# A change to a kernel

A Trainium2 kernel in Tile. Each change is traced through the code before it is run; then its result is given, and at the end why.

## The inputs

From the reference program:

~~~python
D_MODEL = 1024
BATCH = 1
SEQ = 2048
DEPTH = 1
CTX_LEN = 256
GRID_W = 64
D_MIX = D_MODEL
D_CONV = D_MIX // 4
CONV_K = 31
D_SSM = D_MIX // 2
SSM_HEAD_DIM = 64
SSM_HEADS = D_SSM // SSM_HEAD_DIM
SSM_GROUPS = 2
SSM_STATE = 128
SSM_CONV_K = 4
SSM_CHUNK = 64
D_XBC = D_SSM + 2 * SSM_GROUPS * SSM_STATE
D_POOL = D_MIX - D_CONV - D_SSM
POOL_WINDOWS = (2, 4, 8, 16)
POOL_GROUP = D_POOL // len(POOL_WINDOWS)
D_FF = 2816
FFN_K = 3
IN_SPLITS = (D_CONV, 2 * D_CONV, 2 * D_CONV + D_SSM, 2 * D_CONV + D_SSM + D_XBC, 2 * D_CONV + D_SSM + D_XBC + 2 * SSM_HEADS)
IN_COLS = IN_SPLITS[-1] + D_POOL
N_MOD = 6
DEEPNORM_ALPHA = (2.0 * DEPTH) ** 0.25
DEEPNORM_BETA = (8.0 * DEPTH) ** -0.25
LN_EPS = 1e-5
RMS_EPS = 1e-5
DT_MIN = 1e-3
DT_MAX = 1e-1
kernel_name = 'hybrid_conv_ssd_pool_dit_block'
F32 = jnp.float32
~~~

The reference program's inputs, by name, type and shape:

~~~text
x: float32 [1, 2048, 1024]
c: float32 [1, 1024]
ctx: float32 [1, 256, 1024]
c_ctx: float32 [1024]
w_mod: float32 [1, 1024, 6144]
b_mod: float32 [1, 6144]
w_in: float32 [1, 1024, 2320]
conv_dw_w: float32 [1, 31, 256]
conv_dw_b: float32 [1, 256]
conv_ln_g: float32 [1, 256]
conv_ln_b: float32 [1, 256]
conv_pw_w: float32 [1, 256, 256]
conv_pw_b: float32 [1, 256]
ssm_conv_w: float32 [1, 2, 4, 1024]
ssm_conv_b: float32 [1, 2, 1024]
ssm_dt_bias: float32 [1, 2, 8]
ssm_A_log: float32 [1, 2, 8]
ssm_D: float32 [1, 2, 8]
ssm_norm_g: float32 [1, 512]
pool_w: float32 [1, 4, 64, 64]
pool_scale: float32 [1, 256]
w_out: float32 [1, 1024, 1024]
ln1_g: float32 [1, 1024]
ln1_b: float32 [1, 1024]
w_up: float32 [1, 1024, 5632]
ffn_dw_w: float32 [1, 3, 3, 2816]
ffn_dw_b: float32 [1, 2816]
w_down: float32 [1, 2816, 1024]
ln2_g: float32 [1, 1024]
ln2_b: float32 [1, 1024]
~~~

## The kernel

This version passes the check below. Parts that the changes do not touch are left out, as marked.

~~~python
from contextlib import ExitStack
import concourse.bass as bass
import concourse.tile as tile
from concourse import mybir
from concourse.masks import make_identity
F32 = mybir.dt.float32
F32R = mybir.dt.float32r
AL = mybir.AluOpType
AF = mybir.ActivationFunctionType
PSUM = bass.MemoryType.PSUM
P = 128
SEQ = 2048
# ... lines 13 to 15 left out
DSSM = 512
DFF = 2816
NF = DFF // P
CH = 512
NCH = SEQ // CH
NSUB = CH // P
HEADS = 8
TAPS = 31
# ... lines 24 to 26 left out
GW = 64
SB = 2
CUT = 704
YB = 3
LAG = TAPS // 2
COLS = [
    ("dw_w", 2 * TAPS), ("dw_b", 2), ("ln_g", 2), ("ln_b", 2), ("pw_b", 2),
    ("sc_w", 2 * 8 * 4), ("sc_b", 2 * 8), ("p_scale", 2), ("p_inv", 2),
# ... lines 35 to 42 left out
class Kern:
    def __init__(self, tc, t, scratch):
        self.tc, self.nc, self.t, self.s = tc, tc.nc, t, scratch
    def run(self):
        tc, t = self.tc, self.t
        with ExitStack() as es:
            self.cp = es.enter_context(tc.tile_pool(name="cp", bufs=1))
# ... lines 50 to 75 stand in the diff
            self.p3 = e3.enter_context(tc.tile_pool(name="p3", bufs=2, reuse_waits="tile"))
            for _ in self.mix(NCH - 1, cat):
                pass
            self.ffn_pre()
            hs = self.ffn_h2(NCH - 1)
            for c in reversed(range(1, NCH)):
# ... lines 82 to 88 stand in the diff
            e2.close()
            e1.close()
            self.pd = es.enter_context(tc.tile_pool(name="pd", bufs=1, side="right", reuse_waits="tile"))
            wd = []
            for f, _ in enumerate(self.ffn_up(0, hs)):
                if f % 2:
                    wd.append(self.down_w(0, f // 2))
            e3.close()
            eb.close()
            self.dn = es.enter_context(tc.tile_pool(name="dn", bufs=8, space=PSUM, reuse_waits="tile"))
# ... lines 99 to 104 stand in the diff
    def bank(self, pool, name):
        return pool.tile([P, 512], F32, tag="b", name=name)
    def col(self, n, i):
        return self.cols[:, COFF[n] + i : COFF[n] + i + 1]
    def split(self, src, hi, lo):
        nc = self.nc
        nc.scalar.activation(hi, src, AF.Copy)
        nc.gpsimd.tensor_tensor(lo, src, hi.bitcast(F32), AL.subtract)
    def load_w(self, src, name):
        w = self.wp.tile([P, 1024], F32, tag="wraw", name=f"wr_{name}")
        hi = self.wp.tile([P, 1024], F32R, tag="whi", name=f"wh_{name}", bufs=3)
        lo = self.wp.tile([P, 1024], F32R, tag="wlo", name=f"wl_{name}", bufs=3)
        self.nc.sync.dma_start(w.rearrange("p (k t) -> p k t", k=2) if len(src.shape) == 3 else w, src)
        self.split(w, hi, lo)
        return hi, lo
    def mm3(self, out, a, b, first, last):
        nc = self.nc
        nc.tensor.matmul(out, a[0], b[0], start=first, stop=False)
        nc.tensor.matmul(out, a[0], b[1], start=False, stop=False)
        nc.tensor.matmul(out, a[1], b[0], start=False, stop=last)
    def rstd(self, out, var, pool, n, name, scale=1.0, eps=LN_EPS, np_=P):
        nc = self.nc
        v = pool.tile([P, n], F32, tag=f"rv{n}", name=f"rv_{name}")[:np_]
        nc.vector.tensor_scalar(v, var, scale, eps, AL.mult, AL.add)
# ... lines 129 to 133 left out
        nc.vector.tensor_scalar(q, q, -0.5, 1.5, AL.mult, AL.add)
# ... lines 135 to 148 left out
    def ssd_consts(self):
# ... lines 150 to 164 left out
        nc.vector.tensor_scalar(self.Arow, self.Arow, -1.0, 0.0, AL.mult, AL.add)
        self.acol = {}
        self.state = [None, None]
    def mod_first(self):
# ... lines 169 to 173 left out
        with tc.tile_pool(name="pm", bufs=2) as pm:
            for q in range(2):
                js = slice(4 * q, 4 * q + 4)
                bank = self.bank(self.mm, f"mod{q}")
                acc = [pm.tile([P, 512], F32, tag=f"ma{m}", name=f"ma{q}_{m}", bufs=1) for m in range(2)]
                for k in range(KD):
                    w = pm.tile([P, 1024], F32, tag="wm", name=f"wm{q}_{k}", bufs=8)
                    nc.sync.dma_start(w, t["w_mod"][q, k])
                    nc.tensor.matmul(bank[0:2, :], self.scol[:, k, :], w[:, 512:1024], start=(k == 0), stop=(k == KD - 1))
                    for m in range(2):
                        sk = self.scol[:, k, m : m + 1]
                        if k == 0:
                            nc.vector.tensor_scalar(acc[m], w[:, 0:512], sk, 0.0, AL.mult, AL.add)
                        else:
                            nc.vector.scalar_tensor_tensor(acc[m], w[:, 0:512], sk, acc[m], AL.mult, AL.add)
                row = pm.tile([2, 512], F32, tag="mrow", name=f"mrow{q}")
                nc.scalar.activation(row, bank[0:2, :], AF.Copy)
                tp = self.bank(self.si, f"modT{q}")
                for j in range(4):
                    nc.tensor.transpose(tp[:, 2 * j : 2 * j + 2], row[:, j * P : (j + 1) * P], self.ident[0:2, 0:2])
                    for m in range(2):
                        o = 8 + 4 * j + 2 * m
                        nc.tensor.matmul(tp[:, o : o + 2], acc[m][:, j * P : (j + 1) * P], self.ones[:, 0:2], start=True, stop=True)
                bq = [bm[:, g, js].unsqueeze(2).to_broadcast([P, 4, 2]) for g in range(2)]
                nc.vector.tensor_tensor(mc[:, 0, js, :], tp[:, 8:24].rearrange("p (j m b) -> p j m b", m=2, b=2)[:, :, :, 0], bq[0], AL.add)
                nc.vector.scalar_tensor_tensor(mc[:, 1, js, :], tp[:, 0:8].rearrange("p (j m) -> p j m", m=2), 1.0, bq[1], AL.add, AL.add)
# ... lines 200 to 208 stand in the diff
                nc.vector.tensor_scalar(acc, w, sk, 0.0, AL.mult, AL.add)
            else:
                nc.vector.scalar_tensor_tensor(tot if k == KD - 1 else acc, w, sk, acc, AL.mult, AL.add)
        ps = self.bank(self.lo, f"modp{q}")
        for j in range(4):
            nc.tensor.matmul(ps[:, 2 * j : 2 * j + 2], tot[:, j * P : (j + 1) * P], self.ones[:, 0:2], start=True, stop=True)
        nc.vector.tensor_tensor(
            self.modc2[:, 4 * q : 4 * q + 4], ps[:, 0:8].rearrange("p (j m) -> p j m", m=2)[:, :, 0],
            self.cols[:, COFF["bmod"] + 16 + 4 * q : COFF["bmod"] + 20 + 4 * q], AL.add)
    def mod_finish(self):
        nc = self.nc
        s1 = self.modc2[:, 16:24]
        nc.vector.tensor_scalar(s1, s1, 1.0, 1.0, AL.mult, AL.add)
        g1 = self.cols[:, COFF["ln1_g"] : COFF["ln1_g"] + 8]
        b1 = self.cols[:, COFF["ln1_b"] : COFF["ln1_b"] + 8]
        nc.vector.tensor_tensor(self.h2s, s1, g1, AL.mult)
        nc.vector.tensor_tensor(self.h2b, s1, b1, AL.mult)
        nc.vector.tensor_tensor(self.h2b, self.h2b, self.modc2[:, 8:16], AL.add)
        self.g1a = self.cp.tile([P, 8], F32, name="g1a")
        nc.vector.tensor_scalar(self.g1a, self.modc2[:, 0:8], 1.0 / ALPHA, 0.0, AL.mult, AL.add)
        for r, o in ((1, 24),):
            tp = self.bank(self.mm, f"grT{r}")
            nc.tensor.transpose(tp[0:8, 0:P], self.modc2[:, o : o + 8], self.ident)
            gr = self.p1.tile([8, P], F32, tag="grow", name=f"grow{r}", bufs=1)
            nc.vector.tensor_copy(gr, tp[0:8, 0:P])
            nc.sync.dma_start(self.s[f"g{r + 1}"][0].rearrange("(a b) -> a b", b=P), gr)
    def make_h(self, src, n, m, name):
        nc, p1 = self.nc, self.p1
        hs = []
        for k in range(KD):
            x = self.pc.tile([P, 512], F32, tag="xr", name=f"x_{name}_{k}", bufs=3)
            nc.sync.dma_start(x[:, :n], src(k))
            hi = self.ph.tile([P, 512], F32R, tag="hhi", name=f"hhi_{name}_{k}", bufs=8)
            lo = self.ph.tile([P, 512], F32R, tag="hlo", name=f"hlo_{name}_{k}", bufs=8)
            nc.scalar.activation(x[:, :n], x[:, :n], AF.Identity, bias=self.modc[:, k, m : m + 1], scale=self.modc[:, 8 + k, m : m + 1])
            self.split(x[:, :n], hi[:, :n], lo[:, :n])
            hs.append((hi, lo))
        return hs
    def proj(self, w, hs, n, name, order=tuple(range(KD))):
        ps = self.bank(self.mm, f"ps_{name}")
# ... lines 249 to 252 left out
    def conv4(self, out, raw, lo, n, d, j, name):
        nc = self.nc
        acc = self.pc.tile([P, 515], F32, tag="cacc", name=f"ca_{name}", bufs=3)
# ... lines 256 to 264 left out
    def dt_path(self, hs, n, key, name):
        nc, sp = self.nc, self.sp
        ns = n // P
        ps = self.bank(self.mm, f"dt_{name}")
# ... lines 269 to 277 left out
            return (self.p1 if tag[2] == "_" else sp).tile([P, cols], F32, tag=tag, name=f"{tag}_{name}", bufs=bufs)
# ... lines 279 to 287 left out
        nc.scalar.activation(e, e, AF.Exp, scale=-1.0)
# ... lines 289 to 305 left out
        cps = self.bank(self.si, f"cum_{name}")
# ... lines 307 to 326 left out
        rows = self.p1.tile([32, 2, P], F32, tag="arows", name=f"ar_{name}", bufs=1)
        V.tensor_copy(rows[0:nh], cps[0:nh, 256:512].rearrange("p (d l) -> p d l", d=2))
        return rows
    def ssd_in(self, d, key, s, ui, off, want_y, name):
        nc, sp = self.nc, self.sp
        dt, cum, ex = self.acol[key]
        sl = slice(off, off + P)
        def hb(v):
            return v.unsqueeze(2).to_broadcast([P, 8, 64])
        def h3(v):
# ... lines 337 to 343 stand in the diff
            nc.scalar.activation(E, E, AF.Exp, scale=-1.0)
        bps = self.bank(self.si, f"bps_{name}")
        for g in range(2):
            nc.tensor.transpose(bps[:, g * P : (g + 1) * P], ui[4 + g][:, sl], self.ident)
# ... lines 348 to 357 stand in the diff
            r["E"] = E
# ... lines 359 to 370 stand in the diff
            r["C"] = [ui[6 + g][:, sl] for g in range(2)]
        r["btm"], r["xde"] = btm, xde
        return r
    def ssd_out(self, d, key, s, r, name):
        nc, sp = self.nc, self.sp
        dt, cum, ex = self.acol[key]
        def hb(v):
            return v.unsqueeze(2).to_broadcast([P, 8, 64])
        def h3(v):
            return v.rearrange("p (h e) -> p h e", h=8)
        st = self.state[d]
        sps = self.bank(self.so, f"st_{name}")
        for g in range(2):
            nc.tensor.matmul(sps[:, g * 256 : (g + 1) * 256], r["btm"][:, g * P : (g + 1) * P], r["xde"][:, g * 256 : (g + 1) * 256], start=True, stop=True)
        new = (sp if d else self.p1).tile([P, 512], F32, tag=f"state{d}", name=f"state_{name}")
        if st is None:
            nc.vector.tensor_copy(new, sps)
        else:
            nc.gpsimd.tensor_tensor(h3(new), h3(st), hb(ex[:, 1, d, s, :]), AL.mult)
            nc.vector.tensor_tensor(new, new, sps, AL.add)
        self.state[d] = new
        if "E" not in r:
            return None
# ... lines 394 to 400 stand in the diff
        for h in range(8):
            nc.tensor.matmul(yd[:, h * 64 : (h + 1) * 64], r["E"][:, h, :], r["xdt"][:, h * 64 : (h + 1) * 64], start=True, stop=True)
        nc.vector.tensor_tensor(y, y, yd, AL.add)
        return y
    def ctx_part(self):
        nc, t, p1 = self.nc, self.t, self.p1
        n = CTX
        hs = self.make_h(lambda k: t["ctxT"][k], n, 1, "ctx")
        uf = []
        for j in range(6):
            ps = self.proj(self.load_w(t["w_x"][j], f"cx{j}"), hs, n, f"cx{j}")
# ... lines 412 to 414 left out
            nc.scalar.activation(raw[:, 3 : 3 + n], ps[:, :n], AF.Copy)
            f = self.p1.tile([P, 512], F32, tag="uf", name=f"uf_cx{j}", bufs=8)
            self.conv4(f[:, :n], raw, 0, n, 0, j, f"cxf{j}")
            self.conv4(f[:, n : 2 * n], raw, 3, n, 1, j, f"cxb{j}")
            uf.append(f)
        self.dt_path(hs, n, "x", "ctx")
        for i in range(2):
            for d, s, o in ((0, i, i * P), (1, 1 - i, n + (1 - i) * P)):
                nm = f"c{d}_{i}"
                self.ssd_out(d, "x", s, self.ssd_in(d, "x", s, uf, o, False, nm), nm)
    def sweep1(self):
        nc, t, p1 = self.nc, self.t, self.p1
        wd = self.pc.tile([P, 512], F32, tag="xr", name="wd_raw", bufs=3)[:, 0:320].rearrange("p (k c) -> p k c", k=8)
        nc.sync.dma_start(wd, t["w_dt"])
        hi = p1.tile([P, 8, 40], F32R, name="wd_hi", bufs=1)
        lo = p1.tile([P, 8, 40], F32R, name="wd_lo", bufs=1)
        self.split(wd, hi, lo)
        self.wdt = (hi, lo)
        self.pw = self.sp.tile([P, 2, 256], F32, name="pw", bufs=1)
        nc.sync.dma_start(self.pw, t["conv_pw_w"].rearrange("(k p) c -> p k c", p=P))
        self.plw = self.sp.tile([P, 2, P], F32, name="plw", bufs=1)
        nc.sync.dma_start(self.plw, t["pool_w"])
        self.pedge = self.sp.tile([P, 2, 16], F32, name="pedge", bufs=1)
        nc.sync.dma_start(self.pedge, t["pool_edge"])
        self.ctx_part()
        self.hal = None
        zero = p1.tile([P, LAG], F32, name="zero", bufs=1)
        nc.gpsimd.memset(zero, 0.0)
# ... lines 443 to 464 stand in the diff
                nc.gpsimd.memset(raw[:, 0:3], 0.0)
            else:
                nc.gpsimd.tensor_copy(raw[:, 0:3], self.hal[:, j, :])
            nc.scalar.activation(raw[:, 3:515], ps, AF.Copy)
            if last:
# ... lines 470 to 472 left out
            f = self.p1.tile([P, 512], F32, tag="uf", name=f"uf{c}_{j}", bufs=8)
            self.conv4(f, raw, 0, n, 0, j, f"f{c}_{j}")
            uf[j] = f
            b = self.pc.tile([P, 515], F32, tag="ubc", name=f"ub{c}_{j}", bufs=2)
            i0 = 3 if c == 0 else 0
            m = 515 - i0 if last else 512 - i0
            self.conv4(b[:, :m], raw, i0, m, 1, j, f"b{c}_{j}")
# ... lines 480 to 516 stand in the diff
        for j in range(2):
# ... lines 518 to 523 stand in the diff
        for j in range(4):
            pz = self.proj(self.load_w(t["w_x"][14 + j], f"z{c}_{j}"), hs, n, f"z{c}_{j}")
# ... lines 526 to 531 stand in the diff
                nc.tensor.transpose(tp[:, j * P : (j + 1) * P], zt[j][:, i * P : (i + 1) * P], self.ident)
# ... lines 533 to 566 stand in the diff
                if k % 6 == 0:
                    yield
            accs.append(out)
        mv = self.lp.tile([P, 4, 2], F32, tag="cmv", name=f"cmv{c}")
        cv = []
        for q in (0, 2):
            tp = self.bank(self.lo, f"ct{c}_{q}")
            for s in range(2):
# ... lines 575 to 581 stand in the diff
                cv.append(x)
                st = self.lp.tile([P, 6], F32, tag="cst", name=f"cst{c}_{q}_{s}")
                nc.vector.bn_stats(st, x)
                nc.vector.bn_aggr(mv[:, q + s, :], st)
        rs = self.lp.tile([P, 4], F32, tag="crs", name=f"crs{c}")
        self.rstd(rs, mv[:, :, 1], self.lp, 4, f"c{c}")
        for s in range(4):
            nc.vector.tensor_scalar(cv[s], cv[s], mv[:, s, 0:1], rs[:, s : s + 1], AL.subtract, AL.mult)
        yield
        for j in range(2):
            bt = self.bank(self.lo, f"cb{c}_{j}")
            for s in range(4):
                nc.tensor.transpose(bt[:, s * P : (s + 1) * P], cv[s][:, j * P : (j + 1) * P], self.ident)
            nc.scalar.activation(accs[j], bt, AF.Silu, bias=self.col("ln_b", j), scale=self.col("ln_g", j))
        yield
        for m in range(2):
# ... lines 598 to 606 stand in the diff
        b = pb[:, j, :]
        s2 = cb.tile([P, 544], F32, tag="ps2", name=f"ps2_{c}_{j}", bufs=1)
        s4 = cb.tile([P, 544], F32, tag="ps4", name=f"ps4_{c}_{j}", bufs=1)
        def dbl(dst, src, i0, m, sh, p0=0):
            G.tensor_tensor(dst[p0:, i0 : i0 + m], src[p0:, i0 : i0 + m], src[p0:, i0 + sh : i0 + sh + m], AL.add)
        if j == 0:
            dbl(s2, b, 13, n + 2, 1)
            dbl(s4, s2, 13, n, 2, 64)
            parts = [(0, s2, 14), (64, s4, 13)]
        else:
            dbl(s2, b, 7, n + 14, 1)
            dbl(s4, s2, 7, n + 12, 2)
# ... lines 619 to 625 stand in the diff
                nc.vector.tensor_tensor(sm[pr, off : off + 8], sm[pr, off : off + 8], self.pedge[pr, j, 0:8], AL.mult)
            if c == NCH - 1:
                e = off + n - 8
                nc.vector.tensor_tensor(sm[pr, e : e + 8], sm[pr, e : e + 8], self.pedge[pr, j, 8:16], AL.mult)
# ... lines 630 to 636 stand in the diff
        self.nc.sync.dma_start(r, src.to_broadcast([P, n]))
# ... lines 638 to 651 stand in the diff
        for i in range(4):
            cat[2 + i] = (ybh[:, i, :], ybl[:, i, :])
# ... lines 654 to 662 stand in the diff
            yf = p2.tile([P, 512], F32, tag="yf", name=f"yfr{nm}", bufs=YB)
# ... lines 664 to 671 stand in the diff
            rs = p2.tile([P, 1], F32, tag="yrs", name=f"yrs{nm}")
            self.rstd(rs, sq, p2, 1, f"y{nm}", scale=1.0 / DSSM, eps=RMS_EPS)
            nc.vector.scalar_tensor_tensor(yf, yf, rs, self.ngr, AL.mult, AL.mult)
            tp = self.bank(self.lo, f"yt{nm}")
            for i in range(4):
                nc.tensor.transpose(tp[:, i * P : (i + 1) * P], yf[:, i * P : (i + 1) * P], self.ident)
            tp3 = tp.rearrange("p (i l) -> p i l", i=4)
            ts = slice(s * P, (s + 1) * P)
# ... lines 680 to 696 stand in the diff
            yield from self.mix_rows(c, cat)
    def mix_rows(self, c, cat):
        nc, t = self.nc, self.t
        cs = slice(c * CH, (c + 1) * CH)
        xs = self.mx.tile([P, 4, 1024], F32, tag="xt", name=f"xt{c}", bufs=1)
        def turn(f):
            tp = self.bank(self.lo, f"rT{c}_{f}")
            for i in range(4):
                nc.tensor.transpose(tp[:, i * P : (i + 1) * P], rt[f][:, i * P : (i + 1) * P], self.ident)
# ... lines 706 to 712 stand in the diff
            rt.append(x)
            if f:
                turn(f - 1)
            yield
        turn(7)
        for i in range(4):
            x = xs[:, i, :]
            mv, rs = self.ln_stat(x, self.lp, f"l1_{c}_{i}", LN_EPS / ALPHA ** 2)
            nc.vector.tensor_scalar(x, x, mv[:, 0:1], rs, AL.subtract, AL.mult)
            nc.sync.dma_start(self.s[f"x1n{c}"][i * P : (i + 1) * P, :], x)
        yield
        for f in range(8):
            tp = self.bank(self.lo, f"ht{c}_{f}")
            for i in range(4):
                nc.tensor.transpose(tp[:, i * P : (i + 1) * P], xs[:, i, f * P : (f + 1) * P], self.ident)
            h = self.lp.tile([P, 512], F32, tag="ctv", name=f"h2_{c}_{f}")
            nc.scalar.activation(h, tp, AF.Identity, bias=self.h2b[:, f : f + 1], scale=self.h2s[:, f : f + 1])
            nc.sync.dma_start(self.s[f"h2T{c}"][f], h)
            if f % 4 == 3:
                yield
# ... lines 733 to 742 left out
    def ffn_pre(self):
        nc, p3 = self.nc, self.p3
        self.gbuf = []
        for i in range(3):
            g = p3.tile([P, 12, 66], F32, name=f"gbuf{i}", bufs=1)
            nc.gpsimd.memset(g, 0.0)
            self.gbuf.append(g)
        self.gi = 0
    def ffn_rows(self):
# ... lines 752 to 755 left out
        for r in (self.agr, self.abr):
            nc.gpsimd.tensor_scalar(r, r, ALPHA, 0.0, AL.mult, AL.add)
        self.l2g = self.row(p4, t["ln_rows"][2:3, :], "l2g")
        self.l2b = self.row(p4, t["ln_rows"][3:4, :], "l2b")
    def ffn_h2(self, c):
        nc, p3 = self.nc, self.p3
        n = CH if c == NCH - 1 else CH + P
        hs = []
        for k in range(KD):
            h = p3.tile([P, CH + P], F32, tag="h2r", name=f"h2r{c}_{k}")
# ... lines 766 to 773 stand in the diff
    def ffn_up(self, c, hs):
        nc, t, p3 = self.nc, self.t, self.p3
        n = CH if c == NCH - 1 else CH + P
        v0 = P if c else 0
        spans = [(v0, n - v0)] if c else [(0, n // 2), (n // 2, n // 2)]
        for f in range(NF):
            G = self.gbuf[self.gi % 3]
            self.gi += 1
            if c < NCH - 1:
                car = p3.tile([P, 3, GW], F32, tag="car", name=f"car{c}_{f}", bufs=3)
                nc.sync.dma_start(car, self.s[f"gc{c + 1}"][f])
            w = self.load_w(t["w_up"][f, 0], f"ug{c}_{f}")
            ps = self.bank(self.mm, f"ug{c}_{f}")
            for k in range(KD):
                self.mm3(ps, [v[:, k * P : (k + 1) * P] for v in w], [v[:, 0:CH] for v in hs[k]], k == 0, k == KD - 1)
            nc.scalar.activation(G[:, 1:9, 1:65], ps.rearrange("p (r w) -> p r w", w=GW), AF.Copy)
            if c < NCH - 1:
# ... lines 791 to 793 left out
            accf = p3.tile([P, CH + P], F32, tag="fg", name=f"fg{c}_{f}")
            wc = [self.col("f_w", f * 9 + i) for i in range(9)]
            for o, m in spans:
                r0, nr = 1 + o // GW, m // GW
                acc = self.bank(self.cv, f"fa{c}_{f}_{o}")[:, :m].rearrange("p (r w) -> p r w", w=GW)
                nc.scalar.activation(acc, G[:, r0 : r0 + nr, 1:65], AF.Identity, bias=self.col("f_b", f), scale=wc[4])
                for i in range(9):
                    if i != 4:
                        dr, dc = r0 - 1 + i // 3, i % 3
                        nc.vector.scalar_tensor_tensor(acc, G[:, dr : dr + nr, dc : dc + GW], wc[i], acc, AL.mult, AL.add)
                nc.scalar.activation(accf[:, o - v0 : o - v0 + m], acc.rearrange("p r w -> p (r w)"), AF.Gelu_apprx_tanh)
            w = self.load_w(t["w_up"][f, 1], f"uv{c}_{f}")
            g = p3.tile([P, CH + P], F32, tag="g", name=f"g{c}_{f}", bufs=3)
            for o, m in spans:
                ps = self.bank(self.mm, f"uv{c}_{f}_{o}")[:, :m]
# ... lines 809 to 815 left out
    def down_w(self, hf, kp):
        nc = self.nc
        w = self.wp.tile([P, 1024], F32, tag="wraw", name=f"wr_d{hf}_{kp}")
        hi = self.pd.tile([P, 1024], F32R, tag="dh", name=f"dh{hf}_{kp}", bufs=NF // 2)
        lo = self.pd.tile([P, 1024], F32R, tag="dl", name=f"dl{hf}_{kp}", bufs=NF // 2)
# ... lines 821 to 823 left out
    def ffn_down(self, wd):
        nc, p4 = self.nc, self.p4
        part = {}
        for hf in range(2):
            hsl = slice(hf * 512, (hf + 1) * 512)
            for c in reversed(range(NCH)):
                end = hf == 1 and c == 0
                acc = [self.bank(self.dn, f"d{c}_{hf}_{i}") for i in range(4)]
# ... lines 832 to 853 left out
                for i in range(4):
                    if hf == 0:
                        m = part[c, i] = p4.tile([P, 512], F32, tag="part", name=f"fm{c}_{i}", bufs=16)
                        nc.vector.tensor_tensor(m, acc[i], self.g2r[:, hsl], AL.mult)
                    else:
                        r = rs[i]
                        nc.vector.tensor_tensor(r[:, 0:512], r[:, 0:512], part[c, i], AL.add)
                        m = p4.tile([P, 512], F32, tag="fm", name=f"fn{c}_{i}")
                        nc.vector.tensor_tensor(m, acc[i], self.g2r[:, hsl], AL.mult)
                        (nc.gpsimd if end else nc.vector).tensor_tensor(r[:, hsl], r[:, hsl], m, AL.add)
# ... lines 864 to 867 left out
    def res_row(self, c, i):
# ... lines 869 to 872 left out
        nc.vector.tensor_tensor(r, r, self.abr, AL.add)
        return r
    def finish_row(self, c, i, r):
        nc, t = self.nc, self.t
        mv, rsd = self.ln_stat(r, self.lp, f"l2_{c}_{i}")
        r0 = c * CH + i * P
        if c > 0:
            nc.vector.scalar_tensor_tensor(r, r, mv[:, 0:1], self.l2g, AL.subtract, AL.mult)
            nc.vector.scalar_tensor_tensor(r, r, rsd, self.l2b, AL.mult, AL.add)
        else:
            nb = self.lp.tile([P, 1], F32, tag="lnb", name=f"nb{c}_{i}")
            nc.vector.scalar_tensor_tensor(nb, mv[:, 0:1], -1.0, rsd, AL.mult, AL.mult)
            nc.scalar.activation(r, r, AF.Identity, bias=nb, scale=rsd)
            for e, a, b in ((nc.vector, 0, CUT), (nc.gpsimd, CUT, 1024)):
                e.tensor_tensor(r[:, a:b], r[:, a:b], self.l2g[:, a:b], AL.mult)
                e.tensor_tensor(r[:, a:b], r[:, a:b], self.l2b[:, a:b], AL.add)
        nc.sync.dma_start(t["out"][r0 : r0 + P, :], r)
SCRATCH = {
    "ub": (8, P, SEQ), "g1": (1, D), "g2": (1, D), "br": (4, P, SEQ + 2 * LAG),
# ... lines 892 to 898 stand in the diff
    import numpy as np
    def a(n):
        return np.asarray(inp[n], dtype=np.float32) if np.asarray(inp[n]).dtype != np.float32 else np.asarray(inp[n])
# ... lines 902 to 968 left out
def build(arrays, debug=()):
# ... lines 970 to 973 left out
    with tile.TileContext(nc, schedule_with_timeline_sim=True) as tc:
        with tc.tile_pool(name="scr", bufs=1, space=bass.MemoryType.DRAM) as dp:
# ... lines 976 to 989 left out
~~~

## The check

Each version is built for the chip and then run in the instruction-level simulator with its race detector on. The run must end, and the outputs must be finite and agree with the reference within bounds. A version can fail by a data race, a semaphore race, a deadlock, NaN or inf, wrong values, a read of memory that it has not written, or a refusal by the build. The simulator fills memory that was never written with NaN and refuses most reads of bytes that still belong to an earlier tile. Tile gives a tile its slot at its first write; tiles of one tag take their slots in the order in which the code first writes them, while other ready work may be reordered; a deadlock over slots is found when the kernel is built.

## Change 1, to the kernel above

~~~diff
--- before.py
+++ after.py
@@ -50,26 +50,27 @@
             self.wp = es.enter_context(tc.tile_pool(name="wp", bufs=2))
             self.lp = es.enter_context(tc.tile_pool(name="lp", bufs=2))
             ea, eb = ExitStack(), ExitStack()
-            self.banks(ea, (("mm", 4), ("si", 1), ("so", 2), ("lo", 1)))
+            self.banks(ea, (("mm", 3), ("cc", 1), ("si", 1), ("so", 2), ("lo", 1)))
             self.consts()
+            self.cbs = ExitStack()
             e1, e2, e3, e4, e5 = (ExitStack() for _ in range(5))
             self.sp = e1.enter_context(tc.tile_pool(name="sp", bufs=2, side="right"))
             self.ssd_consts()
             self.pc = e5.enter_context(tc.tile_pool(name="pc", bufs=2, side="right"))
             self.mod_first()
-            self.p1 = self.ss = e4.enter_context(tc.tile_pool(name="p1", bufs=2))
+            self.p1 = e4.enter_context(tc.tile_pool(name="p1", bufs=2))
             e7 = ExitStack()
-            self.ph = e7.enter_context(tc.tile_pool(name="ph", bufs=8))
-            self.sweep1()
+            self.ph = e7.enter_context(tc.tile_pool(name="ph", bufs=12))
+            self.sd = [self.p1, self.p1]
+            tail, side = self.sweep1()
             e5.close()
             e7.close()
-            self.p2 = e2.enter_context(tc.tile_pool(name="p2", bufs=2, side="right", reuse_waits="tile"))
+            self.p2 = e2.enter_context(self.right("p2"))
             self.ngr = self.row(self.p2, t["norm_row"], "ngr")
             cat = [None] * 8
-            for _ in self.bwd(NCH - 1, cat):
-                pass
-            for _ in self.branches(NCH - 1, cat, self.p1, (self.mm, self.mm)):
-                pass
+            with self.right("ss") as self.sd[1]:
+                for _ in self.merge(tail, self.bwd(NCH - 1, cat, NSUB), side):
+                    pass
             e4.close()
             ea.close()
             self.banks(eb, (("mm", 3), ("cv", 2), ("si", 1), ("so", 1), ("lo", 1)))
@@ -82,7 +83,8 @@
                 side = self.back(c - 1)
                 for f, _ in enumerate(self.ffn_up(c, hs)):
                     next(side, None)
-                    next(side, None)
+                    if c == NCH - 1 or f % 2:
+                        next(side, None)
                 for _ in side:
                     pass
                 hs = self.ffn_h2(c - 1)
@@ -99,6 +101,15 @@
             self.p4 = es.enter_context(tc.tile_pool(name="p4", bufs=2, reuse_waits="tile"))
             self.ffn_rows()
             self.ffn_down(wd)
+    def right(self, name):
+        return self.tc.tile_pool(name=name, bufs=2, side="right", reuse_waits="tile")
+    def merge(self, *gens):
+        gens = list(gens)
+        while gens:
+            for g in list(gens):
+                if next(g, gens) is gens:
+                    gens.remove(g)
+            yield
     def banks(self, es, what):
         for n, b in what:
             setattr(self, n, es.enter_context(self.tc.tile_pool(name=n, bufs=b, space=PSUM, reuse_waits="tile")))
@@ -200,9 +211,9 @@
     def mod_half(self, q):
         nc, t, p1 = self.nc, self.t, self.p1
         acc = self.bank(self.lo, f"macp{q}")
-        tot = self.p1.tile([P, 512], F32, tag="c31", name=f"macc{q}", bufs=4)
+        tot = self.p1.tile([P, 512], F32, tag="c31", name=f"macc{q}", bufs=3)
         for k in range(KD):
-            w = self.p1.tile([P, 512], F32, tag="c31", name=f"wm2_{q}_{k}", bufs=4)
+            w = self.p1.tile([P, 512], F32, tag="c31", name=f"wm2_{q}_{k}", bufs=3)
             nc.sync.dma_start(w, t["w_mod2"][q, k])
             sk = self.scol[:, k, 0:1]
             if k == 0:
@@ -337,7 +348,7 @@
             return v.rearrange("p (h e) -> p h e", h=8)
         r = {}
         if want_y:
-            E = self.ss.tile([P, 8, P], F32, tag="E", name=f"E_{name}", bufs=SB)
+            E = self.sd[d].tile([P, 8, P], F32, tag="E", name=f"E_{name}", bufs=SB)
             nc.sync.dma_start(E, self.s[f"arow{key}"][d, s].unsqueeze(0).to_broadcast([P, 8, P]))
             for h in range(8):
                 nc.scalar.activation(E[:, h, :], E[:, h, :], AF.Relu, bias=cum[:, d, s, h : h + 1], scale=-1.0)
@@ -348,10 +359,10 @@
         if want_y:
             for g in range(2):
                 nc.tensor.matmul(bps[:, 256 + g * P : 256 + (g + 1) * P], ui[4 + g][:, sl], ui[6 + g][:, sl], start=True, stop=True)
-        btm = self.ss.tile([P, 256], F32, tag="btm", name=f"btm_{name}", bufs=SB)
+        btm = self.sd[d].tile([P, 256], F32, tag="btm", name=f"btm_{name}", bufs=SB)
         nc.scalar.activation(btm, bps[:, 0:256], AF.Copy)
         if want_y:
-            gtm = self.ss.tile([P, 2, P], F32, tag="gtm", name=f"gtm_{name}", bufs=2)
+            gtm = self.sd[d].tile([P, 2, P], F32, tag="gtm", name=f"gtm_{name}", bufs=2)
             nc.vector.tensor_tensor(gtm, bps[:, 256:512].rearrange("p (g l) -> p g l", g=2), self.tri[:, d, :].unsqueeze(1).to_broadcast([P, 2, P]), AL.mult)
             E4 = E.rearrange("p (g h) l -> p g h l", g=2)
             nc.vector.tensor_tensor(E4, E4, gtm.unsqueeze(2).to_broadcast([P, 2, 4, P]), AL.mult)
@@ -359,12 +370,12 @@
         xps = self.bank(self.si, f"xps_{name}")
         for i in range(4):
             nc.tensor.transpose(xps[:, i * P : (i + 1) * P], ui[i][:, sl], self.ident)
-        xde = self.ss.tile([P, 512], F32, tag="xde", name=f"xde_{name}", bufs=SB)
+        xde = self.sd[d].tile([P, 512], F32, tag="xde", name=f"xde_{name}", bufs=SB)
         nc.vector.tensor_tensor(h3(xde), h3(xps), hb(ex[:, 2, d, s, :]), AL.mult)
         if want_y:
-            xdt = self.ss.tile([P, 512], F32, tag="xdt", name=f"xdt_{name}", bufs=SB)
+            xdt = self.sd[d].tile([P, 512], F32, tag="xdt", name=f"xdt_{name}", bufs=SB)
             nc.vector.tensor_tensor(h3(xdt), h3(xps), hb(dt[:, d, s, :]), AL.mult)
-            xD = self.ss.tile([P, 512], F32, tag="xD", name=f"xD_{name}", bufs=SB)
+            xD = self.sd[d].tile([P, 512], F32, tag="xD", name=f"xD_{name}", bufs=SB)
             nc.scalar.activation(xD, xps, AF.Copy)
             nc.gpsimd.tensor_tensor(h3(xD), h3(xD), hb(self.drow[:, d, :]), AL.mult)
             r["xdt"], r["xD"] = xdt, xD
@@ -394,7 +405,7 @@
         yo = self.bank(self.so, f"yo_{name}")
         for g in range(2):
             nc.tensor.matmul(yo[:, g * 256 : (g + 1) * 256], r["C"][g], st[:, g * 256 : (g + 1) * 256], start=True, stop=True)
-        y = self.ss.tile([P, 512], F32, tag="y", name=f"y_{name}")
+        y = self.sd[d].tile([P, 512], F32, tag="y", name=f"y_{name}", bufs=NSUB if d else 2)
         nc.vector.tensor_tensor(h3(y), h3(yo), hb(ex[:, 0, d, s, :]), AL.mult)
         nc.gpsimd.tensor_tensor(y, y, r["xD"], AL.add)
         yd = self.bank(self.so, f"yd_{name}")
@@ -443,22 +454,56 @@
         for q in range(4):
             for o in (0, LAG + SEQ):
                 nc.sync.dma_start(self.s["br"][q, :, o : o + LAG], zero)
+        side = self.mods()
         for c in range(NCH):
-            self.chunk(c)
-            if c == 0:
-                self.mod_finish()
-    def chunk(self, c):
+            side = self.chunk(c, side)
+        return side
+    def mods(self):
+        for q in range(8):
+            self.mod_half(q)
+            yield
+        self.mod_finish()
+    def scan_fwd(self, c, uf):
+        ins = {}
+        def fwd(s):
+            ins[s] = self.ssd_in(0, c, s, uf, s * P, True, f"f{c}_{s}")
+        def out(s):
+            y = self.ssd_out(0, c, s, ins[s], f"f{c}_{s}")
+            self.nc.sync.dma_start(self.s[f"yf{c}"][s * P : (s + 1) * P, :], y)
+        fwd(0)
+        yield
+        for s in range(NSUB):
+            if s + 1 < NSUB:
+                fwd(s + 1)
+                yield
+            out(s)
+            yield
+    def chunk(self, c, side):
         nc, t, p1 = self.nc, self.t, self.p1
         n = CH
         last = c == NCH - 1
+        def tick():
+            next(side, None)
         hs = self.make_h(lambda k: t["xT"][k, :, c * CH : (c + 1) * CH], n, 0, f"c{c}")
         rows = self.dt_path(hs, n, c, f"c{c}")
         for d in range(2):
             nc.sync.dma_start(self.s[f"arow{c}"][d].rearrange("s h l -> (s h) l"), rows[:, d, :])
-        self.glu(c, hs)
+        tick()
+        for _ in self.glu(c, hs):
+            tick()
+        conv = self.branches(c if last else c - 1, p1, self.cc) if c else None
+        if c:
+            side = self.merge(side, conv, conv)
+        for _ in self.ppool(c, hs):
+            tick()
+        for _ in self.zproj(c, hs):
+            tick()
+        if c and not last:
+            for _ in side:
+                pass
         hal = None if last else p1.tile([P, 8, 3], F32, tag="hal", name=f"hal{c}")
         uf = [None] * 8
-        for qi, j in enumerate((4, 5, 6, 7, 0, 1, 2, 3)):
+        for j in (4, 5, 6, 7, 0, 1, 2, 3):
             ps = self.proj(self.load_w(t["w_x"][j], f"x{c}_{j}"), hs, n, f"x{c}_{j}")
             raw = self.pc.tile([P, 518], F32, tag="raw", name=f"raw{c}_{j}", bufs=3)
             if c == 0:
@@ -480,37 +525,26 @@
             t0 = c * CH - 3 + i0
             nc.sync.dma_start(self.s["ub"][j, :, t0 : t0 + m], b[:, :m])
             if c == 0:
-                self.mod_half(qi)
+                tick()
         self.hal = hal
-        def fwd(s):
-            nm = f"f{c}_{s}"
-            ins[s] = self.ssd_in(0, c, s, uf, s * P, True, nm)
-        def out(s):
-            y = self.ssd_out(0, c, s, ins[s], f"f{c}_{s}")
-            nc.sync.dma_start(self.s[f"yf{c}"][s * P : (s + 1) * P, :], y)
-        ins = {}
-        self.ppool(c, hs)
-        for s in range(SB - 1):
-            fwd(s)
-        if not last:
-            self.zproj(c, hs)
-        for s in range(NSUB):
-            out(s)
-            if s + SB - 1 < NSUB:
-                fwd(s + SB - 1)
-        if last:
-            self.zproj(c, hs)
+        if c == 0:
+            for _ in side:
+                pass
+        scan = self.scan_fwd(c, uf)
+        return (scan, conv) if last else scan
     def glu(self, c, hs):
         nc, t, p1, n = self.nc, self.t, self.p1, CH
         gl = p1.tile([P, 2, CH], F32, tag="gl", name=f"gl{c}")
         for j in range(2):
             pg = self.proj(self.load_w(t["w_x"][10 + j], f"g{c}_{j}"), hs, n, f"g{c}_{j}")
             sg = p1.tile([P, 512], F32, tag="z", name=f"sg{c}_{j}")
+            yield
             nc.scalar.activation(sg, pg, AF.Tanh, scale=0.5)
             nc.vector.tensor_scalar(sg, sg, 0.5, 0.5, AL.mult, AL.add)
             pv = self.proj(self.load_w(t["w_x"][8 + j], f"a{c}_{j}"), hs, n, f"a{c}_{j}")
             nc.vector.tensor_tensor(gl[:, j, :], pv, sg, AL.mult)
             nc.sync.dma_start(self.s["br"][j, :, LAG + c * CH : LAG + (c + 1) * CH], gl[:, j, :])
+            yield
     def ppool(self, c, hs):
         nc, t, p1, n = self.nc, self.t, self.p1, CH
         pb = p1.tile([P, 2, CH], F32, tag="gl", name=f"pb{c}")
@@ -518,6 +552,7 @@
             pp = self.proj(self.load_w(t["w_x"][12 + j], f"p{c}_{j}"), hs, n, f"p{c}_{j}")
             nc.scalar.activation(pb[:, j, :], pp, AF.Copy)
             nc.sync.dma_start(self.s["br"][2 + j, :, LAG + c * CH : LAG + (c + 1) * CH], pb[:, j, :])
+            yield
     def zproj(self, c, hs):
         nc, t, p1, n = self.nc, self.t, self.p1, CH
         zt = []
@@ -526,6 +561,7 @@
             z = p1.tile([P, 512], F32, tag="zt", name=f"zt{c}_{j}", bufs=4)
             nc.scalar.activation(z, pz, AF.Copy)
             zt.append(z)
+            yield
         for i in range(4):
             tp = self.bank(self.lo, f"zT{c}_{i}")
             for j in range(4):
@@ -533,34 +569,30 @@
             z = p1.tile([P, 512], F32, tag="z", name=f"zs{c}_{i}", bufs=2)
             nc.scalar.activation(z, tp, AF.Silu)
             nc.sync.dma_start(self.s[f"zs{c}"][i * P : (i + 1) * P, :], z)
-    def branches(self, c, cat, cb, banks):
+            yield
+    def branches(self, c, cb, bank):
         nc = self.nc
         t0 = c * CH
-        win = []
-        for q in range(2):
-            b = cb.tile([P, 2, CH + 2 * LAG], F32, tag="win", name=f"win{c}_{q}")
+        def win(q):
+            b = cb.tile([P, 2, CH + 2 * LAG], F32, tag="win", name=f"win{c}_{q}", bufs=1)
             nc.sync.dma_start(b, self.s["br"][2 * q : 2 * q + 2, :, t0 : t0 + CH + 2 * LAG].rearrange("j p t -> p j t"))
-            win.append(b)
-        yield
-        yield from self.conv_branch(c, cat, cb, win[0], banks)
+            return b
+        yield from self.conv_branch(c, cb, win(0), bank)
+        b = win(1)
         for j in range(2):
-            self.pool_branch(c, cat, cb, win[1], j)
-            yield
-    def high_low(self, ps, cat, j, name, **kw):
-        nc = self.nc
-        y = self.lp.tile([P, 512], F32, tag="ctv", name=f"y_{name}")
-        nc.scalar.activation(y, ps, **kw)
-        hi = self.p2.tile([P, 512], F32R, tag="yah", name=f"yh_{name}", bufs=4)
-        lo = self.p2.tile([P, 512], F32R, tag="yal", name=f"yl_{name}", bufs=4)
-        self.split(y, hi, lo)
-        cat[j] = (hi, lo)
-    def conv_branch(self, c, cat, cb, gl, banks):
+            self.pool_branch(c, cb, b, j)
+            yield
+    def keep(self, cb, ps, c, q, **kw):
+        y = cb.tile([P, 512], F32, tag="cvt", name=f"ya{c}_{q}")
+        self.nc.scalar.activation(y, ps, **kw)
+        self.nc.sync.dma_start(self.s[f"yac{c}"][q], y)
+    def conv_branch(self, c, cb, gl, bank):
         nc = self.nc
         accs = []
         for j in range(2):
             w = [self.col("dw_w", j * TAPS + k) for k in range(TAPS)]
-            out = cb.tile([P, CH], F32, tag="c31", name=f"c31_{c}_{j}", bufs=4)
-            acc = self.bank(banks[j], f"c31p_{c}_{j}")
+            out = cb.tile([P, CH], F32, tag="c31", name=f"c31_{c}_{j}", bufs=3)
+            acc = self.bank(bank, f"c31p_{c}_{j}") if bank else out
             nc.scalar.activation(acc, gl[:, j, 0:CH], AF.Identity, bias=self.col("dw_b", j), scale=w[0])
             for k in range(1, TAPS):
                 nc.vector.scalar_tensor_tensor(out if k == TAPS - 1 else acc, gl[:, j, k : k + CH], w[k], acc, AL.mult, AL.add)
@@ -575,7 +607,7 @@
                 for j in range(2):
                     o = s * 256 + j * P
                     nc.tensor.transpose(tp[:, o : o + P], accs[j][:, (q + s) * P : (q + s + 1) * P], self.ident)
-            v = self.lp.tile([P, 512], F32, tag="ctv", name=f"ctv{c}_{q}")
+            v = cb.tile([P, 512], F32, tag="cvt", name=f"ctv{c}_{q}")
             nc.scalar.activation(v, tp, AF.Copy)
             for s in range(2):
                 x = v[:, s * 256 : (s + 1) * 256]
@@ -598,9 +630,9 @@
             ps = self.bank(self.lo, f"pw{c}_{m}")
             for k in range(2):
                 nc.tensor.matmul(ps, self.pw[:, k, m * P : (m + 1) * P], accs[k], start=(k == 0), stop=(k == 1))
-            self.high_low(ps, cat, m, f"a{c}_{m}", func=AF.Identity, bias=self.col("pw_b", m), scale=1.0)
+            self.keep(cb, ps, c, m, func=AF.Identity, bias=self.col("pw_b", m), scale=1.0)
         yield
-    def pool_branch(self, c, cat, cb, pb, j):
+    def pool_branch(self, c, cb, pb, j):
         nc = self.nc
         G = nc.gpsimd
         n = CH
@@ -619,7 +651,7 @@
             dbl(s2, s4, 7, n + 8, 4)
             dbl(s4, s2, 7, n, 8, 64)
             parts = [(0, s2, 11), (64, s4, 7)]
-        r = cb.tile([P, CH], F32, tag="c31", name=f"pr{c}_{j}", bufs=4)
+        r = cb.tile([P, CH], F32, tag="c31", name=f"pr{c}_{j}", bufs=3)
         for p0, sm, off in parts:
             pr = slice(p0, p0 + 64)
             if c == 0:
@@ -630,7 +662,7 @@
             nc.vector.scalar_tensor_tensor(r[pr, :], sm[pr, off : off + n], self.cols[pr, COFF["p_inv"] + j : COFF["p_inv"] + j + 1], b[pr, LAG : LAG + n], AL.mult, AL.subtract)
         ps = self.bank(self.lo, f"pl{c}_{j}")
         nc.tensor.matmul(ps, self.plw[:, j, :], r, start=True, stop=True)
-        self.high_low(ps, cat, 6 + j, f"c{c}_{j}", func=AF.Copy, scale=self.col("p_scale", j))
+        self.keep(cb, ps, c, 2 + j, func=AF.Copy, scale=self.col("p_scale", j))
     def row(self, pool, src, name):
         n = src.shape[-1]
         r = pool.tile([P, n], F32, name=name, bufs=1)
@@ -638,14 +670,25 @@
         return r
     def back(self, c):
         cat = [None] * 8
-        def pool(name):
-            return self.tc.tile_pool(name=name, bufs=2, side="right", reuse_waits="tile")
-        with pool("cb") as cb:
-            yield from self.branches(c, cat, cb, (self.si, self.so))
-        with pool("ss") as self.ss:
-            yield from self.bwd(c, cat)
+        if c == NCH - 2:
+            self.cb = self.cbs.enter_context(self.right("cb"))
+            side = self.branches(c, self.cb, None)
+        else:
+            side = iter(())
+        with self.right("ss") as self.sd[1]:
+            yield from self.merge(self.bwd(c, cat, 0), side, side)
+        self.cbs.close()
         yield from self.mix(c, cat)
-    def bwd(self, c, cat):
+    def yac(self, c, cat):
+        nc = self.nc
+        for j in (0, 1, 6, 7):
+            yr = self.mx.tile([P, 512], F32, tag="yac", name=f"yac{c}_{j}")
+            nc.sync.dma_start(yr, self.s[f"yac{c}"][j if j < 2 else j - 4])
+            hi = self.mx.tile([P, 512], F32R, tag="yah", name=f"yah{c}_{j}", bufs=4)
+            lo = self.mx.tile([P, 512], F32R, tag="yal", name=f"yal{c}_{j}", bufs=4)
+            self.split(yr, hi, lo)
+            cat[j] = (hi, lo)
+    def bwd(self, c, cat, lag):
         nc, p2 = self.nc, self.p2
         ybh = p2.tile([P, 4, 512], F32R, tag="ybh", name=f"ybh{c}", bufs=1)
         ybl = p2.tile([P, 4, 512], F32R, tag="ybl", name=f"ybl{c}", bufs=1)
@@ -654,9 +697,11 @@
         ins = {}
         def first(s):
             t0 = c * CH + s * P
-            u = self.ss.tile([P, 8, P], F32, tag="ur", name=f"ubr{c}_{s}")
+            u = self.sd[1].tile([P, 8, P], F32, tag="ur", name=f"ubr{c}_{s}")
             nc.scalar.dma_start(u, self.s["ub"][:, :, t0 : t0 + P].rearrange("j p t -> p j t"))
             ins[s] = self.ssd_in(1, c, s, [u[:, j, :] for j in range(8)], 0, True, f"b{c}_{s}")
+        def scan(s):
+            ins[s] = self.ssd_out(1, c, s, ins[s], f"b{c}_{s}")
         def rest(s):
             nm = f"{c}_{s}"
             rs_ = slice(s * P, (s + 1) * P)
@@ -664,8 +709,7 @@
             nc.sync.dma_start(yf, self.s[f"yf{c}"][rs_, :])
             zs = p2.tile([P, 512], F32, tag="yf", name=f"zsr{nm}", bufs=YB)
             nc.sync.dma_start(zs, self.s[f"zs{c}"][rs_, :])
-            y = self.ssd_out(1, c, s, ins[s], f"b{nm}")
-            nc.vector.tensor_tensor(yf, yf, y, AL.add)
+            nc.vector.tensor_tensor(yf, yf, ins[s], AL.add)
             nc.vector.tensor_tensor(yf, yf, zs, AL.mult)
             sq = p2.tile([P, 1], F32, tag="sq", name=f"sq{nm}")
             nc.scalar.activation(zs, yf, AF.Square, accum_out=sq)
@@ -680,17 +724,22 @@
             nc.scalar.activation(ybh[:, :, ts], tp3, AF.Copy)
             nc.vector.tensor_tensor(ybl[:, :, ts], tp3, ybh[:, :, ts].bitcast(F32), AL.subtract)
         order = list(reversed(range(NSUB)))
-        for s in order[: SB - 1]:
-            first(s)
-            yield
+        first(order[0])
+        yield
         for n, s in enumerate(order):
-            if n + SB - 1 < NSUB:
-                first(order[n + SB - 1])
+            if n + 1 < NSUB:
+                first(order[n + 1])
                 yield
+            scan(s)
+            if not lag:
+                rest(s)
+            yield
+        for s in order if lag else ():
             rest(s)
             yield
     def mix(self, c, cat):
-        with self.tc.tile_pool(name="mx", bufs=2, side="right", reuse_waits="tile") as self.mx:
+        with self.right("mx") as self.mx:
+            self.yac(c, cat)
             if c < NCH - 1:
                 yield
                 yield
@@ -706,7 +755,7 @@
             nc.scalar.activation(xs[:, :, f * P : (f + 1) * P], tp.rearrange("p (i l) -> p i l", i=4), AF.Copy)
         rt = []
         for f in range(8):
-            x = self.mx.tile([P, 512], F32, tag="rt", name=f"rt{c}_{f}", bufs=3)
+            x = self.mx.tile([P, 512], F32, tag="rt", name=f"rt{c}_{f}", bufs=2)
             nc.sync.dma_start(x, t["xT"][f, :, cs])
             ps = self.proj(self.load_w(t["w_o"][f], f"o{c}_{f}"), cat, CH, f"o{c}_{f}", (0, 1, 6, 7, 2, 3, 4, 5))
             nc.vector.scalar_tensor_tensor(x, ps, self.g1a[:, f : f + 1], x, AL.mult, AL.add)
@@ -766,8 +815,8 @@
             nc.sync.dma_start(h[:, 0:CH], self.s[f"h2T{c}"][k])
             if n > CH:
                 nc.sync.dma_start(h[:, CH:n], self.s[f"h2T{c + 1}"][k, :, 0:P])
-            hi = p3.tile([P, CH + P], F32R, tag="h2h", name=f"h2h{c}_{k}", bufs=12)
-            lo = p3.tile([P, CH + P], F32R, tag="h2l", name=f"h2l{c}_{k}", bufs=12)
+            hi = p3.tile([P, CH + P], F32R, tag="h2h", name=f"h2h{c}_{k}", bufs=11)
+            lo = p3.tile([P, CH + P], F32R, tag="h2l", name=f"h2l{c}_{k}", bufs=11)
             self.split(h[:, :n], hi[:, :n], lo[:, :n])
             hs.append((hi, lo))
         return hs
@@ -892,7 +941,7 @@
 }
 for _c in range(NCH):
     SCRATCH.update({
-        f"yf{_c}": (CH, DSSM), f"zs{_c}": (CH, DSSM), f"h2T{_c}": (8, P, CH),
+        f"yf{_c}": (CH, DSSM), f"zs{_c}": (CH, DSSM), f"yac{_c}": (4, P, CH), f"h2T{_c}": (8, P, CH),
         f"x1n{_c}": (CH, D), f"gs{_c}": (NF, P, CH), f"gc{_c}": (NF, P, 3, GW), f"arow{_c}": (2, NSUB, HEADS, P),
     })
 def layout(inp):
~~~

### Trace

1. Hunks in order.
- `run`: PSUM becomes mm 3, cc 1, si 1, so 2, lo 1. `self.ss` becomes the list `self.sd`. The last forward scan now runs inside `merge` with `bwd`, and `ph` gets a default of 12.
- FFN loop: fewer side steps when c < 3.
- `right` and `merge` are new.
- `mod_half`: tag c31 goes from 4 to 3.
- `ssd_in`/`ssd_out`: pools come from `sd[d]`, and y has NSUB slots for d=1.
- `sweep1`/`mods`/`scan_fwd`/`chunk`: work becomes generators stepped by `tick`.
- `glu`, `ppool`, `zproj`: yields added.
- `branches`, `keep`, `conv_branch`: results go to DRAM `yac{c}`, tag win has 1 slot, tag cvt is new.
- `back`, `yac`, `bwd(lag)`: rearranged.
- `mix`: rt 3 to 2; `ffn_h2`: h2h/h2l 12 to 11; SCRATCH gains yac.

2. PSUM. 3+1+1+2+1 = 8 banks of one 512-column fp32 tile each, which the Trainium skill's PSUM page gives as the whole of a partition. `eb` opens after `ea.close()`, and `self.cc` is used only by `branches` called from `chunk`. Exact fit.

3. Does `merge` handle the same generator listed twice? `for g in list(gens)` visits [side, conv, conv]. When conv ends at its first visit, one copy is removed; the second visit again returns the default and removes the other. Python accepts `next` on a finished generator. `tick` closes over the name `side`, so after `side = self.merge(side, conv, conv)` it steps the merge, while the argument was the old object. No self-recursion.

4. Chunk 0. Ticks: 1, then 4 from glu, 2 from ppool, 8 from zproj. `mods` has eight yields, so ticks 1–8 do the halves and tick 9 does `mod_finish`, after the last modc2 write. The c31 tag with 3 slots: `tot` is first written at k=7, when w7 is the only tile still needed, so two slots suffice. lo is used by macp, then modp, within one step, and a zproj `tp` is read by its Silu before the yield. `mod_finish` takes one mm bank after z was read, so it cannot be starved.

5. Chunk 1, window content. conv = branches(0) reads br columns 0..541; columns 527..541 belong to chunk 1. `win(0)` is first reached in the first ppool tick, after all glu writes of q=0,1. `win(1)` follows conv_branch, which yields 5 per j (k=6,12,18,24,30), then three more, 13 in all. Two advances per tick put `win(1)` at advance 14, tick 7; ppool's second write of q=3 precedes tick 2. The left edge was zeroed in sweep1. Thus the reads come after their writers in code order, and the DRAM tile carries the dependency.

6. Does uf get overwritten before its scan reads it? uf has 8 slots, all held by scan(c-1). For c=1,2, `for _ in side: pass` drains before the x loop. For c=3 there is no drain. scan_fwd has 1+6+1 = 8 yields; five ticks come before the merge and ten after, so out(3) of scan(2) is done by the third merged tick. conv(3) has 13+2 = 15 yields and ends in the eighth of ten ticks. Both are exhausted before new uf tiles, so neither a slot cycle nor an old-tile read arises. chunk 3 returns the finished conv, which `run` drops in its first merge round.

7. Last chunk's tail against bwd(3). The tail advances: fwd0, fwd1, out0, fwd2, out1, fwd3, out2, out3 (round 8). bwd with lag 4: first3, first2, scan3, first1, scan2, first0, scan1, scan0 (round 8). `rest(3)` begins in round 9, so every yf3 row is written before its DMA read in code order. Four y tiles live until then, and `bufs=NSUB if d else 2` gives exactly four. E, btm, xde, xdt, xD hold two live inputs against SB=2; ur holds two through r["C"]. The state chain for d=0 and d=1 uses separate tags.

8. Closed pools. `e5.close()` and `e7.close()` precede the tail. The tail touches uf, E, y and state0 in p1, and acol, whose tiles bwd also needs later. pc and ph are not touched. Right stack: sp, p2, ss; later sp, p2, cb, ss, with ss leaving before `self.cbs.close()`, then mx. The order nests. ctx_part calls d=1 with want_y False while sd[1] is p1, so it is defined.

9. cat and yac. bwd fills 2..5, `yac` fills 0,1,6,7 from rows 0,1,2,3. `keep` writes rows m (0,1) and 2+j (2,3). yac3 is written in chunk 3, yac0 and yac1 in chunks 1 and 2, and yac2 in back(2), whose merge ends before mix. Four yah and four yal slots cover the four pairs. The split operands are SBUF, legal for GpSimd, and hi/lo remain F32R.

10. conv with bank None: `acc = out`, an ACT write and then exact in-place vector updates of SBUF. With cc, the vector engine reads PSUM once per instruction, beside an SBUF window, which the PSUM page's one-PSUM-input rule allows. cvt: v0 and v2 live together in two slots, freed by the cb transposes, before `keep` reuses them. c31: out0, out1, then pr tiles after the pw matmuls; three slots suffice.

11. rt with 2 slots: turn(f-1) is issued after x_f, freeing the slot that x_{f+1} takes. h2h 11 exceeds the eight live pairs, and the next set follows the last use.

12. Space. During the first merge: ss is E 8192, btm 2048, gtm 2048, xde/xdt/xD 12288, y 8192, ur 8192 = 40960. p2 is about 24900. p1 loses ur 8192, win 4352, c31 2048 and gains cvt 4096, net −10496. That gives about 55360 beyond the old p1, against the visible pc plus ph of the passing sweep, 22784+32768 = 55552. It fits narrowly. In back(2): cb is 4352+6144+4352+4096 = 18944, with ss 59904; p2 loses 16384 and p3 5120, leaving 38400 against the former 36864, growth 1536 bytes. The full total needs tiles in left-out lines (cp and sp among them), so this cannot be closed exactly. The mix phase shrinks by 3072.

13. Weighing. The counted interleavings all place writers before readers, and slot counts equal or exceed live tiles. The open point is the 1536-byte growth in back(2), a possible space refusal. The riskiest new access is the read of yf3 in `rest`, closed by `for s in order if lag else ():`, which starts after round 8. The forecast is a pass, with a build refusal for space as the next possibility.

Verdict before the run: it passes the check (chance of passing: 79 in 100).

### Result

The version passed the check.

## Why change 1 passed

A near version produced NaN or inf:

~~~text
NonfiniteError: scr_br_60 has 3840 nan elements, 2.7675276752767526%
~~~

From that version to this one:

~~~diff
--- before.py
+++ after.py
@@ -492,6 +492,6 @@
         for _ in self.glu(c, hs):
             tick()
-        conv = self.branches(c, p1, self.cc) if last else None
-        if last:
+        conv = self.branches(c if last else c - 1, p1, self.cc) if c else None
+        if c:
             side = self.merge(side, conv, conv)
         for _ in self.ppool(c, hs):
@@ -532,10 +532,5 @@
                 pass
         scan = self.scan_fwd(c, uf)
-        if last:
-            return scan, conv
-        if c == NCH - 2:
-            return scan
-        conv = self.branches(c, p1, self.cc)
-        return self.merge(scan, conv, conv)
+        return (scan, conv) if last else scan
     def glu(self, c, hs):
         nc, t, p1, n = self.nc, self.t, self.p1, CH
~~~

`branches(c)` loads columns `t0 : t0 + CH + 2 * LAG` of `br`. For chunk 0 that is 0 to 541, and columns 527 to 541 are written only by chunk 1's `glu` and `ppool`. By the code, the read must therefore stand after the next chunk's write.

The near version ended chunk 0 with `return self.merge(scan, conv, conv)`. Chunk 1's first `tick()`, before `glu`, therefore started `win(0)`. The right margin was unwritten: 2 rows × 128 partitions × 15 columns = 3840 elements, out of 2 × 128 × 542 = 138752, or 2.7675%. Both numbers match the message exactly.

The passing version builds `self.branches(c if last else c - 1, p1, self.cc)` only after the `glu` loop, and `side = self.merge(side, conv, conv)` first advances it in `ppool`. By then both `glu` rows of chunk 1 are written. `win(1)` comes at advance 14, in the seventh merged tick, after `ppool`'s two rows. Chunk 3 has its right margin zeroed in `sweep1`, so it may run its own branch. Chunk 2's branch waits for `back`.

On a chip. No chip run of this version is shown, and a pass in the simulator leaves that open.

The trace in hindsight. The forecast was right. Step 5 decided it: columns 527..541 belong to the next chunk, and `win(0)` follows all `glu` writes. The recounts agree: 13 yields in `conv_branch`, 8 in `scan_fwd`, 40960 bytes for `ss`, growth of 1536 bytes in `back`. Step 12 left the full space total open because it rests on left-out lines; the result settles that the build accepts it. Step 13 named the `yf3` read as riskiest, while the near run broke on the window that step 5 had closed.

To carry over. When a branch that reads a halo is moved into generators stepped during a later chunk, find the tick of its first read and check that the neighbouring chunk has by then written the halo columns.
